# A change to a kernel

A Trainium2 kernel in Tile. Each change is traced through the code before it is run; then its result is given, and at the end why.

## The inputs

From the reference program:

~~~python
D_MODEL = 1024
BATCH = 1
SEQ = 1024
DEPTH = 1
CTX_LEN = 256
GRID_W = 64
EPS = 1e-6
ATT_HEADS = 8
ATT_KV_HEADS = 2
ATT_GROUP = ATT_HEADS // ATT_KV_HEADS
ATT_HEAD_DIM = 64
WINDOW = 128
ATT_BLOCK = 128
ROPE_BASE = 10000.0
ROPE_AXIS_DIM = ATT_HEAD_DIM // 2
ML_HEADS = 4
ML_V_DIM = 128
ML_QK_DIM = 64
ML_CHUNK = 64
ML_CONV = 3
ATT_WIDTH = ATT_HEADS * ATT_HEAD_DIM
ATT_KV_WIDTH = ATT_KV_HEADS * ATT_HEAD_DIM
ML_WIDTH = ML_HEADS * ML_V_DIM
ML_QK_WIDTH = ML_HEADS * ML_QK_DIM
ML_GATES = 4 * ML_HEADS
MIX_WIDTH = ATT_WIDTH + ML_WIDTH
FFN_HIDDEN = -(-8 * D_MODEL // (3 * 256)) * 256
COLS = (ATT_WIDTH, ATT_KV_WIDTH, ATT_KV_WIDTH, ML_QK_WIDTH, ML_QK_WIDTH, ML_WIDTH, ML_WIDTH, ML_GATES)
IN_WIDTH = sum(COLS)
SPLIT_AT = tuple(sum(COLS[:i + 1]) for i in range(len(COLS) - 1))
kernel_name = 'hymba_style_mlstm_swa_sandwich_adaln_block'
_drawn_inputs = setup_inputs
def setup_inputs(seed: int = 0) -> dict:
    key = jax.random.key(seed)
    ks = jax.random.split(key, 20)
    nrm = lambda k, shape, s: jax.random.normal(k, shape, jnp.float32) * s
    fgt = jnp.linspace(3.0, 6.0, ML_HEADS, dtype=jnp.float32)
    zh = jnp.zeros((ML_HEADS,), jnp.float32)
    gate_base = jnp.concatenate([zh, fgt, zh, fgt])
    return {
        'x': nrm(ks[0], (BATCH, SEQ, D_MODEL), 1.0),
        'c': nrm(ks[1], (BATCH, D_MODEL), 1.0),
        'ctx': nrm(ks[2], (BATCH, CTX_LEN, D_MODEL), 1.0),
        'c_ctx': nrm(ks[3], (D_MODEL,), 1.0),
        'w_ada': nrm(ks[4], (DEPTH, D_MODEL, 6 * D_MODEL), 0.5 * D_MODEL ** -0.5),
        'b_ada': nrm(ks[5], (DEPTH, 6 * D_MODEL), 0.02),
        'g_pre_mix': 1.0 + nrm(ks[6], (DEPTH, D_MODEL), 0.05),
        'w_in': nrm(ks[7], (DEPTH, D_MODEL, IN_WIDTH), D_MODEL ** -0.5),
        'w_conv_qk': nrm(ks[8], (DEPTH, ML_CONV, 2 * ML_QK_WIDTH), ML_CONV ** -0.5),
        'b_gates': gate_base[None, :] + nrm(ks[9], (DEPTH, ML_GATES), 0.1),
        'attn_sink': nrm(ks[10], (DEPTH, ATT_HEADS), 0.5),
        'g_mlstm_out': 1.0 + nrm(ks[11], (DEPTH, ML_WIDTH), 0.05),
        'w_out': nrm(ks[12], (DEPTH, MIX_WIDTH, D_MODEL), MIX_WIDTH ** -0.5),
        'g_post_mix': 1.0 + nrm(ks[13], (DEPTH, D_MODEL), 0.05),
        'g_pre_ffn': 1.0 + nrm(ks[14], (DEPTH, D_MODEL), 0.05),
        'w_ffn_in': nrm(ks[15], (DEPTH, D_MODEL, 2 * FFN_HIDDEN), D_MODEL ** -0.5),
        'w_ffn_out': nrm(ks[16], (DEPTH, FFN_HIDDEN, D_MODEL), FFN_HIDDEN ** -0.5),
        'g_post_ffn': 1.0 + nrm(ks[17], (DEPTH, D_MODEL), 0.05),
    }
def setup_inputs(seed=0):
    import zlib
    import numpy as np
    out = dict(_drawn_inputs(seed))
    spreads = {}
    factors = {'g_pre_mix': 2.849,
     'attn_sink': 64.0,
     'g_mlstm_out': 4.108,
     'g_post_mix': 3.656,
     'g_pre_ffn': 2.853,
     'g_post_ffn': 3.802}
    for name, (base, spread) in spreads.items():
        noise = np.random.default_rng([zlib.crc32(name.encode()), seed]).standard_normal(out[name].shape)
        drawn = base * np.exp(spread * noise) if base else spread * noise
        out[name] = __import__('jax').numpy.asarray(drawn.astype(out[name].dtype))
    for name, factor in factors.items():
        out[name] = (out[name] * factor).astype(out[name].dtype)
    return out
~~~

## The kernel

This version passes the check below. Parts that the changes do not touch are left out, as marked.

~~~python
from contextlib import ExitStack
import numpy as np
import concourse.bacc as bacc
import concourse.bass as bass
import concourse.tile as tile
from concourse import mybir
from concourse.bass_utils import run_bass_kernel_spmd
F32 = mybir.dt.float32
F32R = mybir.dt.float32r
AF = mybir.ActivationFunctionType
ALU = mybir.AluOpType
PSUM = bass.MemoryType.PSUM
ADD, SUB, MUL, MAX, MIN = ALU.add, ALU.subtract, ALU.mult, ALU.max, ALU.min
P = 128
D = 1024
KT = D // P
S = 1024
NT = S // P
L = 256
NC_ = L // P
H = 2816
HT = H // P
# ... lines 23 to 26 left out
CID, CUP, CLO, CSEL, CIND = 0, 128, 256, 384, 512
# ... lines 28 to 33 left out
def body(tc, x, ctx, vecs, bcv, bada, gqm, gqf, wada, ws1, ws2, wt, wout, wfi, wfo,
# ... lines 35 to 37 left out
    dma = nc.sync.dma_start
    def open_pool(name, bufs=1, side="left", space=None):
        kw = dict(name=name, bufs=bufs, reuse_waits="tile")
        if space is not None:
            kw["space"] = space
        else:
            kw["side"] = side
        p = tc.tile_pool(**kw)
        return p, p.__enter__()
    def close(p):
        p[0].__exit__(None, None, None)
    def split(hi, lo, raw):
        act.copy(hi, raw)
        dve.tensor_tensor(lo, raw, hi.bitcast(F32), SUB)
# ... lines 52 to 55 left out
    def mm3(ps, a, b, first, last, more=False):
        kw = dict(skip_group_check=more)
        pe.matmul(ps, a[0], b[0], start=first, stop=False, **kw)
        pe.matmul(ps, a[0], b[1], start=False, stop=False, **kw)
        pe.matmul(ps, a[1], b[0], start=False, stop=last, **kw)
    def bcast(ap_row, n=P):
        return ap_row.broadcast_to([n, ap_row.shape[-1]])
    def hcast(t, n=4, w=P):
        return t.rearrange("p (h o) -> p h o", o=1).broadcast_to([t.shape[0], n, w])
# ... lines 65 to 71 left out
    ones = c.tile([P, P], F32, name="ones")
    mF = c.tile([P, P], F32, name="mF")
    mB = c.tile([P, P], F32, name="mB")
    csil = c.tile([P, KT, 2], F32, name="csil")
    st = c.tile([P, 64], F32, name="st")
    scol = c.tile([P, 2, KT], F32, name="scol")
    hcol = c.tile([P, 2, KT], F32, name="hcol")
    sfc = c.tile([P, KT], F32, name="sfc")
    hfc = c.tile([P, KT], F32, name="hfc")
# ... lines 81 to 84 left out
    ident = cst[:, CID:CID + P]
# ... lines 86 to 91 left out
    gtm_d = tc.dram_tile([1, D], F32, name="gtm_d")
    rp = open_pool("R")
    def R(k, name, shape, dt=F32):
        t = rp[1].tile([P, RW], dt, name=name, tag=f"r{k}")
        n = int(np.prod(shape))
        v = t[:, 0:n]
        if len(shape) == 2:
            v = v.rearrange("p (a b) -> p a b", b=shape[1])
        elif len(shape) == 3:
            v = v.rearrange("p (a b c) -> p a b c", b=shape[1], c=shape[2])
        elif len(shape) == 4:
            v = v.rearrange("p (a b c d) -> p a b c d", b=shape[1], c=shape[2], d=shape[3])
        return v
# ... lines 105 to 116 left out
    hl = [htp[1].tile([P, 4, S], F32R, name=f"hl{i}") for i in range(2)]
# ... lines 118 to 124 left out
    a_d = tc.dram_tile([P, P], F32, name="a_d")
# ... lines 126 to 138 left out
    def rms_r(dst, ss):
        act.activation(dst, ss, AF.Sqrt, bias=epst, scale=1.0 / D)
        dve.reciprocal(dst, dst)
    def prep_a(i):
        j = i - NT
        xt = xts[i] = R(4 + i % 4, f"xt{i}", (D,))
# ... lines 145 to 150 left out
        xt = xts.pop(i)
        q, j = (0, i) if i < NT else (1, i - NT)
        hs, ls = (hh, hl) if i < NT else (ch, cl)
        tok = slice(j * P, (j + 1) * P)
        rw = hraw.pop(i)
        for b in range(2):
            pt = pa.tile([P, 4, P], F32, name="pt", tag="tp", bufs=2)
# ... lines 158 to 169 left out
        for kt in range(KT):
# ... lines 171 to 173 left out
                wh, wl = (w2_tile(p, kt // 2 % 2, f"wa{p}{sec}_{kt}")[:, 0:D] for p in "hl")
# ... lines 175 to 194 left out
        for kt in range(KT):
# ... lines 196 to 214 left out
        sl = slice((i - NT) * P, (i - NT + 1) * P)
        return ch[b][:, k, sl], cl[b][:, k, sl]
    def slab(i, n, wh, wl):
        ps = pa.tile([P, 512], F32, name="slab", tag="mm", bufs=4)
        for kt in range(KT):
# ... lines 220 to 225 left out
        ps = slab(i, 272, w1h, w1l)
# ... lines 227 to 253 left out
    def gates():
# ... lines 255 to 264 left out
        act.activation(tm, tm, AF.Ln, bias=one)
# ... lines 266 to 278 left out
        src = v[0]
        dve.tensor_copy(src[64:128, 0:128], u[64:128])
        for k in range(7):
            sh = 1 << k
            dst = cm[64:128] if k == 6 else v[(k + 1) % 2][64:128, 0:128]
            dve.tensor_tensor(dst, src[64:128, 0:128], src[64:128, sh:128 + sh], MAX)
            src = v[(k + 1) % 2]
# ... lines 286 to 302 left out
        act.activation(dc, c1, AF.Exp, bias=mc)
# ... lines 304 to 306 left out
        act.activation(win, aa, AF.Exp, bias=mc)
# ... lines 308 to 310 left out
        pt = pa.tile([P, 3, P], F32, name="pgt", tag="gx", bufs=2)
# ... lines 312 to 320 left out
    def rows_of(n, d):
        s_ = n + 2 if d == 0 else 9 - n
# ... lines 323 to 325 left out
    def ml_weights(n):
        wt_ = R(6 + n % 3, f"w{n}", (2, 4, P))
        for d in range(2):
            s_, r0 = rows_of(n, d)
# ... lines 330 to 337 left out
        ps = slab(i, 384, w2h, w2l)
# ... lines 339 to 368 left out
        ps = [pa.tile([P, 512], F32, name=f"t{j}_{i}", tag="mm", bufs=4) for i in range(3 if with_ctx else 2)]
        for kt in range(KT):
# ... lines 371 to 382 left out
    def conv(ps, w, dsts, scale):
        for seg, d in enumerate(dsts):
            n = L if seg else S
            rw = q2.tile([P, S + 2], F32, name="cr", tag="cr")
# ... lines 387 to 401 left out
    def rope(ps, dst, scale):
        a = q2.tile([P, S + 2], F32, name="ra", tag="cr")
        b = R(15, "rb", (S,))
        for i in range(2):
            sl = slice(i * 512, (i + 1) * 512)
# ... lines 407 to 411 left out
    acc = {}
# ... lines 413 to 422 left out
    def ada_rest2(sec):
        a = acc[sec]
        if sec == 2:
            gr = T(1, "gr")[0:1]
            dma(gr, gqm)
            for i in range(2):
                sl = slice(i * 512, (i + 1) * 512)
# ... lines 430 to 434 left out
        ps = pa.tile([P, KT], F32, name=f"ar{sec}", tag="gx", bufs=2)
        for kt in range(KT):
# ... lines 437 to 455 left out
    def state_step(d, s_):
# ... lines 457 to 461 left out
        kp = kps[d]
# ... lines 463 to 477 left out
    qds, qhl, prs, wo = {}, {}, {}, {}
# ... lines 479 to 490 left out
    def ml_queries(d, j):
        t = qpp[1].tile([P, NT, P], F32, name=f"qb{d}{j}", tag="qb", bufs=2)
        for hb in range(2):
            r = d * 64 + 8 + 2 * j + hb
            src = w_d[r:r + 29:4, :].rearrange("(o m) t -> o m t", o=1).broadcast_to([64, NT, P])
# ... lines 496 to 503 left out
    for j, name in enumerate(TILES):
# ... lines 505 to 508 left out
        ps = tproj(j, name in ("mk0", "mk1", "ak"))
# ... lines 510 to 514 left out
        elif name == "ak":
            kr, ks = R(6, "kr", (S,)), R(7, "ks", (S,))
# ... lines 517 to 519 left out
            th = T(0, "kth")
            for a, b, w, dst in ((kr, ks, S, slice(0, S)), (kc[:, 0:L], kc[:, L:2 * L], L, slice(S, S + L))):
# ... lines 522 to 524 left out
                for g in range(2):
                    act.copy(k2[g][0:64, dst], (b if g else a)[0:64])
                    lo = (a if g else b)[64:P]
# ... lines 528 to 542 left out
        if name == "aq3":
            close(p2)
            aqp = open_pool("attq")
# ... lines 546 to 551 left out
            pool.tensor_scalar(nsk, nsk, -1.0, 1.0, MUL, MUL)
# ... lines 553 to 555 left out
            qpp = open_pool("qb")
# ... lines 557 to 559 left out
        if 0 <= j - 3 < 9:
            s_ = j - 3
            if s_ >= 1 and s_ % 2 == 1:
                k = (s_ - 1) // 2
                cst_[k] = R(k, f"cs{k}", (2, 2, 2, 129))
            for d in range(2):
                state_step(d, s_)
    close(qpp)
    close(htp)
    close(psA)
# ... lines 570 to 576 stand in the diff
        return pb.tile([P, 4, P], F32, name="pt", tag="pt", bufs=3)
    wts, qps, hss = {}, {}, {}
    def ml_load(n):
        wts[n] = R((10, 12, 14)[n % 3], f"wl{n}", (2, 4, P))
        dma(wts[n].rearrange("p d h t -> p (d h t)"), w_dr[n])
        qps[n] = R((13, 15)[n % 2], f"qp{n}", (2, 2, P))
        for d in range(2):
            m = 7 - n if d else n
            dma(qps[n][:, d], q_dr[d, :, :, m * P:(m + 1) * P].rearrange("j p t -> p j t"))
        t = R((9, 11)[n % 2], f"hs{n}", (2, 4, P))
        dma(t[:, 1], so_d[:, :, n * P:(n + 1) * P].rearrange("h p t -> p h t"))
        hss[n] = t[:, 0], t[:, 1]
    def ml_scores(n):
        cols = slice(n * P, (n + 1) * P)
        wt_ = wts[n]
        pS = pb.tile([P, 1024], F32, name="s", tag="s", bufs=2)
        for j in range(2):
            for hb in range(2):
                r = slice(hb * 64, hb * 64 + 64)
                pe.matmul(pS[:, hb * 512 + j * P:hb * 512 + (j + 1) * P], mk[j][r, cols], mq[j][r, cols],
                          start=True, stop=True)
        for d in range(2):
            for hb in range(2):
                w = wt_[:, d, hb::2]
                dve.tensor_tensor(w, w, pS[:, hb * 512:hb * 512 + 2 * P].rearrange("p (j t) -> p j t", j=2), MUL)
    def ml_values(n, d, hb):
        wt_, qp_, hs = wts[n], qps[n], hss[n][0]
        s_, r0 = rows_of(n, d)
# ... lines 605 to 613 left out
        dve.scalar_tensor_tensor(dn, den, -1.0, dn, MUL, MAX)
        dve.reciprocal(dn, dn)
        for j in range(2):
            t = hs[:, 2 * j + hb]
            if d == 0:
                act.activation(t, pv[:, j, 0:128], AF.Copy, scale=dn[:, j:j + 1])
            else:
                dve.scalar_tensor_tensor(t, pv[:, j, 0:128], dn[:, j:j + 1], t, MUL, ADD)
    def ml_norm(n):
        hs = hss[n][0]
        sq = qa.tile([P, 4], F32, name="sq", tag="sq", bufs=2)
        for h in range(4):
            junk = qa.tile([P, P], mybir.dt.bfloat16, name="junk", tag="junk")
            act.activation(junk, hs[:, h], AF.Square, accum_out=sq[:, h:h + 1])
        act.activation(sq, sq, AF.Ln, bias=epst, scale=1.0 / 128)
        act.activation(sq, sq, AF.Exp, scale=-0.5)
        pool.tensor_tensor(hs, hs, hcast(sq), MUL)
    def ml_out(n):
        hs, so = hss.pop(n)
        pt = bank()
        for h in range(4):
            pe.transpose(pt[:, h, :], hs[:, h, :], ident)
# ... lines 636 to 642 stand in the diff
        wo[j] = h, l
    def blocks(n):
        kb0, kb1 = max(n - 1, 0), min(n + 1, NT - 1)
        return kb0, kb1, kb1 - kb0 + 1
    class Soft:
        def __init__(self, i):
            self.i = i
            self.n, self.g = items[i]
            self.pr = prs[i] = qa.tile([P, 4, PW], F32, name="pr_", tag="pr", bufs=3)
            sm = qa.tile([P, 2, 4], F32, name="sm", tag="sm", bufs=3)
            self.mn, self.l = sm[:, 0], sm[:, 1]
            pool.tensor_copy(self.pr[:, :, 0:1], nsk[:, 4 * self.g:4 * self.g + 4].rearrange("p (h o) -> p h o", o=1))
        def scores(self, h):
            n, g = self.n, self.g
            kb0, kb1, nb = blocks(n)
            w = nb * P + L
            m0 = 1 if n == 0 else 5 if n == NT - 1 else 0
            s0 = 512 - nb * P
            qh, ql = qhl[self.i]
            ps = pb.tile([P, 1024], F32, name="s", tag="s", bufs=2)
            for o, kc in ((ps[:, s0:512], slice(kb0 * P, (kb1 + 1) * P)), (ps[:, 512:512 + L], slice(S, S + L))):
                pe.matmul(o, qh[:, h, :], k2[g][:, kc], start=True, stop=False)
                pe.matmul(o, ql[:, h, :], k2[g][:, kc], start=False, stop=True)
            dve.tensor_tensor_reduce(out=self.pr[:, h, 1:w + 1], in0=ps[:, s0:s0 + w],
                                     in1=mask[:, m0:m0 + w // P].rearrange("p a b -> p (a b)"), scale=-1.0,
# ... lines 668 to 679 left out
    class Values:
# ... lines 681 to 687 left out
        def tr(self, t):
            pt = bank()
            for h in range(4):
                pe.transpose(pt[:, h, :], self.pr[:, h, 1 + t * P:1 + (t + 1) * P], ident)
            th = qa.tile([P, 4, P], F32R, name="th_", tag="pth", bufs=3)
# ... lines 693 to 695 left out
        def mm(self, t):
            vt = self.kb0 + t if t < self.nb else NT + t - self.nb
            v2 = av2[:, vt, 2 * self.g:2 * self.g + 2].rearrange("p a v -> p (a v)")
            th, tl = self.p.pop(t)
# ... lines 700 to 718 left out
    for i in range(NIT):
# ... lines 720 to 723 left out
        for k in (PLAN_ML if i < NT else PLAN).split():
# ... lines 725 to 733 left out
            elif op == "O":
                b.out()
            elif op == "A" and a:
                a.scores(n)
            elif op == "N" and a:
                a.norm(n)
            elif op == "V" and i < NT:
                ml_values(i, n // 2, n % 2)
            elif op == "x" and i < NT:
                ml_norm(i)
            elif op == "s" and i + 1 < NT:
                ml_scores(i + 1)
            elif op == "z" and 1 <= i <= NT:
                ml_out(i - 1)
            elif op == "l" and i > NT:
                wout_load(NIT - i)
    close(atp)
    close(aqp)
    close(akp)
    close(gp)
    close(vp)
    close(psB)
    psC = open_pool("psC", space=PSUM)
# ... lines 757 to 909 stand in the diff
        elif k == 2:
            s = tm_[p, "s"]
# ... lines 912 to 1096 stand in the diff
    c = np.zeros((P, NCONST), f)
    c[:, CID:CID + P] = np.eye(P, dtype=f)
    c[:, CUP:CUP + P] = np.triu(np.ones((P, P), f))
    c[:, CLO:CLO + P] = np.tril(np.ones((P, P), f))
    r = np.arange(P)
    head, slot, dr = r % 4, (r // 4) % 16, r // 64
    p = np.arange(P)
    c[:, CSEL:CSEL + P] = (head[:, None] % 2 == p[None, :] // 64)
    col = np.arange(64)
    cd, cs, cj = col // 32, (col // 2) % 16, col % 2
    c[:, CIND:CIND + 64] = ((dr[:, None] == cd) & (slot[:, None] == cs) & (head[:, None] // 2 == cj))
    tok = np.arange(S)
    inv = np.power(f(10000.0), -np.arange(16, dtype=f) / f(16)).astype(f)
    row, colp = (tok // 64).astype(f), (tok % 64).astype(f)
    cos, sin = np.zeros((P, S), f), np.zeros((P, S), f)
# ... lines 1112 to 1117 left out
def pack(i):
# ... lines 1119 to 1124 left out
    tiles = {}
# ... lines 1126 to 1141 left out
    wo = a["w_out"][0]
    wop = np.stack([np.concatenate([wo[64 * j:64 * j + 64], wo[256 + 64 * j:256 + 64 * j + 64]], 0) for j in range(4)]
# ... lines 1144 to 1165 left out
~~~

## The check

Each version is built for the chip and then run in the instruction-level simulator with its race detector on. The run must end, and the outputs must be finite and agree with the reference within bounds. A version can fail by a data race, a semaphore race, a deadlock, NaN or inf, wrong values, a read of memory that it has not written, or a refusal by the build. The simulator fills memory that was never written with NaN and refuses most reads of bytes that still belong to an earlier tile. Tile gives a tile its slot at its first write; tiles of one tag take their slots in the order in which the code first writes them, while other ready work may be reordered; a deadlock over slots is found when the kernel is built.

## Change 1, to the kernel above

~~~diff
--- before.py
+++ after.py
@@ -570,7 +570,8 @@
     psB = open_pool("psB", space=PSUM)
     pb = psB[1]
     mixp = open_pool("mix", side="right")
-    mix = [mixp[1].tile([P, 8, P], F32, name=f"mix{n}") for n in range(NT)]
+    mixt = mixp[1].tile([P, NT, 8, P], F32, name="mix")
+    mix = [mixt[:, n] for n in range(NT)]
     atp = open_pool("att")
     qa = atp[1]
     def bank():
@@ -636,7 +637,7 @@
         dve.tensor_tensor(mix[n][:, 4:8, :], pt, so, MUL)
     def wout_load(j):
         h, l = R(2 * j, f"woh{j}", (D,), F32R), R(2 * j + 1, f"wol{j}", (D,), F32R)
-        raw = R(2 * j - 1, f"wor{j}", (D,)) if j else qc.tile([P, D], F32, name="wor0", tag="xt2", bufs=3)
+        raw = R(2 * j - 1, f"wor{j}", (D,)) if j else prp[1].tile([P, 2, D], F32, name="wor0", tag="wr", bufs=2)[:, 0]
         dma(raw, wout[j])
         act.copy(h, raw)
         (pool if j else dve).tensor_tensor(l, raw, h.bitcast(F32), SUB)
@@ -757,153 +758,214 @@
     pc = psC[1]
     prp = open_pool("pre")
     h2p = open_pool("h2")
-    bh = {x: [h2p[1].tile([P, 4, 512], F32R, name=f"b{x}{p}") for p in "hl"] for x in ("11", "21", "22")}
+    bh = {x: [h2p[1].tile([P, 4, 512], F32R, name=f"b{x}{p}", tag=f"b{x}{p}") for p in "hl"] for x in ("11", "21", "22")}
     pC = open_pool("pC")
     qc = pC[1]
-    GTm = qc.tile([P, D], F32, name="GTm")
     x1_d = tc.dram_tile([S, D], F32, name="x1_d")
     a_d = tc.dram_tile([HT, P, S], F32, name="a_d2")
+    s_d = tc.dram_tile([HT, P, S], F32, name="s_d")
+    NJ = HT // 2
+    tb_d = tc.dram_tile([NJ, P, 4, 512], F32, name="tb_d")
+    hid = [i // 2 + NJ * (i % 2) for i in range(HT)]
     wout_load(0)
-    dma(GTm, bcast(gtm_d))
-    def sub(out, a, b, eng=None):
-        (eng or dve).tensor_tensor(out, a, b, SUB)
-    def add(out, a, b, eng=None):
-        (eng or dve).tensor_tensor(out, a, b, ADD)
-    wops = {}
+    order = tc.manual_schedule()
+    order.__enter__()
+    def sub(out, a, b):
+        dve.tensor_tensor(out, a, b, SUB)
+    def add(out, a, b):
+        dve.tensor_tensor(out, a, b, ADD)
+    wops, raws, xts2, mhl, ops_, hx = {}, {}, {}, {}, {}, {}
+    def wload(p):
+        raws[p] = prp[1].tile([P, 2, KT, P], F32, name=f"wr{p}", tag="wr", bufs=2)
+        for h in range(2):
+            dma(raws[p][:, h], wfi[hid[p], h])
     def wgate(p, raw):
         w = prp[1].tile([P, 2, KT, P], F32R, name=f"wg{p}", tag="wg", bufs=3)
         split(w[:, 0], w[:, 1], raw)
         wops[p] = {"11": w[:, :, 0:4], "12": w[:, :, 4:8]}
-    def outproj(n):
-        ps = pc.tile([P, D], F32, name="op", tag="op", bufs=2)
-        xt = qc.tile([P, D], F32, name="xt2", tag="xt2", bufs=3)
-        dma(xt, x[n * P:(n + 1) * P])
-        for hf in (1, 0):
-            mh = qc.tile([P, 4, P], F32R, name="mh", tag="mh", bufs=2)
-            ml = qc.tile([P, 4, P], F32R, name="ml", tag="mlo", bufs=2)
-            split(mh, ml, mix[n][:, 4 * hf:4 * hf + 4, :])
-            for k in range(4):
-                j = 4 * hf + k
-                for i in range(2):
-                    sl = slice(i * 512, (i + 1) * 512)
-                    mm3(ps[:, sl], (mh[:, k], ml[:, k]), (wo[j][0][:, sl], wo[j][1][:, sl]), j == 4, j == 3)
-        return ps, xt
-    def outpost(n, ps, xt):
-        ss, r1, s2, r2 = (st[:, 20 + 4 * n + i:21 + 4 * n + i] for i in range(4))
-        t = qc.tile([P, D], F32, name="t2", tag="tmp", bufs=3)
-        act.activation(t, ps, AF.Square, accum_out=ss)
+    def wq4(p):
+        r = raws[p]
+        return r[:, 0, 0:4], r[:, 0, 4:8], r[:, 1, 0:4], r[:, 1, 4:8]
+    def wsum(p, x):
+        a11, a12, a21, a22 = wq4(p)
+        if x == "S3":
+            sub(a11, a11, a21)
+        elif x == "S1":
+            add(a21, a21, a22)
+        elif x == "S2":
+            sub(a22, a22, a11)
+        else:
+            sub(a12, a12, a22)
+    def xload(n):
+        t = xts2[n] = qc.tile([P, D], F32, name="xt2", tag="xt2", bufs=3)
+        dma(t, x[n * P:(n + 1) * P])
+    def mixsplit(n, hf):
+        h = qc.tile([P, 4, P], F32R, name="mh", tag="mh", bufs=2)
+        l = qc.tile([P, 4, P], F32R, name="ml", tag="mlo", bufs=2)
+        split(h, l, mix[n][:, 4 * hf:4 * hf + 4, :])
+        mhl[n, hf] = h, l
+    def omm(n, hf, ks):
+        if hf and 0 in ks:
+            ops_[n] = pc.tile([P, D], F32, name="op", tag="op", bufs=2)
+        h, l = mhl[n, hf]
+        for k in ks:
+            j = 4 * hf + k
+            for i in range(2):
+                sl = slice(i * 512, (i + 1) * 512)
+                mm3(ops_[n][:, sl], (h[:, k], l[:, k]), (wo[j][0][:, sl], wo[j][1][:, sl]), j == 4, j == 3)
+    def ocol(n):
+        return [st[:, 20 + 4 * n + i:21 + 4 * n + i] for i in range(4)]
+    def opost1(n):
+        ss, r1, _, _ = ocol(n)
+        t = hx[n] = qc.tile([P, D], F32, name="t2", tag="tmp", bufs=2)
+        act.activation(t, ops_[n], AF.Square, accum_out=ss)
         rms_r(r1, ss)
-        dve.scalar_tensor_tensor(t, ps, r1, GTm, MUL, MUL)
-        dve.tensor_tensor(xt, xt, t, ADD)
-        dma(x1_d[n * P:(n + 1) * P], xt)
-        act.activation(t, xt, AF.Square, accum_out=s2)
+        dve.scalar_tensor_tensor(t, ops_[n], r1, GTm, MUL, MUL)
+        add(xts2[n], xts2[n], t)
+    def opost2(n):
+        _, _, s2, r2 = ocol(n)
+        act.activation(hx[n], xts2[n], AF.Square, accum_out=s2)
         rms_r(r2, s2)
-        act.activation(t, xt, AF.Copy, scale=r2)
-        return t
-    rb, rt = {}, {}
-    def outtr(n, t):
-        half, i = n // 4, n % 4
-        tok = slice(i * P, (i + 1) * P)
-        r = mixp[1].tile([P, 2, 4, P], F32, name=f"rq{n}", tag=f"mix{n}")
-        (rt if half else rb)[i] = r
-        raws = []
+        act.activation(hx[n], xts2[n], AF.Copy, scale=r2)
+    def xstore(n):
+        dma(x1_d[n * P:(n + 1) * P], xts2[n])
+    def otr(n):
         for b in range(2):
-            pt = pc.tile([P, 4, P], F32, name="ptc", tag="tp", bufs=2)
+            pt = hx[n, b] = pc.tile([P, 4, P], F32, name="ptc", tag="tp", bufs=2)
             for k in range(4):
                 kk = 4 * b + k
-                pe.transpose(pt[:, k, :], t[:, kk * P:(kk + 1) * P], ident)
-            sl = slice(4 * b, 4 * b + 4)
-            rw = qc.tile([P, 4, P], F32, name="h2w", tag="h2w", bufs=2) if half else r[:, b]
-            dve.tensor_tensor(rw, pt, hcast(sfc[:, sl]), MUL)
-            dve.tensor_tensor(rw, rw, hcast(hfc[:, sl]), ADD)
-            if (half, b) != (1, 0):
-                o = bh[f"{b + 1}{half + 1}"]
-                split(o[0][:, :, tok], o[1][:, :, tok], rw)
-            raws.append(rw)
-        if half:
-            e = dve if i == 3 else pool
-            q11, q21 = rb[i][:, 0], rb[i][:, 1]
-            q12, q22 = raws
-            t1, t3 = r[:, 0], r[:, 1]
-            sub(t3, q22, q12, e)
-            sub(t1, q12, q11, e)
-            add(q11, t3, q11, e)
-            sub(q21, q21, q11, e)
+                pe.transpose(pt[:, k, :], hx[n][:, kk * P:(kk + 1) * P], ident)
+    def omod(n):
+        for kk in range(KT):
+            act.activation(mix[n][:, kk], hx[n, kk // 4][:, kk % 4], AF.Identity, scale=sfc[:, kk:kk + 1],
+                           bias=hfc[:, kk:kk + 1])
+    def bsplit(n, b):
+        half, i = n // 4, n % 4
+        o = bh[f"{b + 1}{half + 1}"]
+        tok = slice(i * P, (i + 1) * P)
+        split(o[0][:, :, tok], o[1][:, :, tok], mix[n][:, 4 * b:4 * b + 4])
+    def tsums(i):
+        q11, q21, q12, q22 = (mix[n][:, 4 * b:4 * b + 4] for n in (i, 4 + i) for b in range(2))
+        sub(q22, q22, q12)
+        sub(q12, q12, q11)
+        add(q11, q22, q11)
+        sub(q21, q21, q11)
+    def h2parts(n, step):
+        if n < 4:
+            bsplit(n, step)
+        elif step == 0:
+            bsplit(n, 1)
+        else:
+            tsums(n - 4)
     def mm_fi(ps, w, b, first):
         for k in range(4):
             mm3(ps, (w[:, 0, k], w[:, 1, k]), b[k], first and k == 0, k == 3, more=not first)
     def bop(x):
         return [(bh[x][0][:, k], bh[x][1][:, k]) for k in range(4)]
     xv, zb, tm_ = {}, {}, {}
-    def banks(p):
+    def fi1(p):
         if p == 2:
             xv[p] = [pc.tile([P, 512], F32, name=f"x2_{i}", tag="fp", bufs=2) for i in range(2)]
         else:
             t = pc.tile([P, D], F32, name=f"xv{p}", tag="op", bufs=2)
             xv[p] = [t[:, 0:512], t[:, 512:D]]
-    def fi1(p):
-        banks(p)
         mm_fi(xv[p][0], wops[p]["11"], bop("11"), True)
     def fi2(p):
         mm_fi(xv[p][1], wops[p]["12"], bop("21"), True)
-    ts = {}
+    th = {}
+    TSRC = {"T2": (8, 0, 0), "T1": (12, 4, 0), "T3": (0, 4, 4), "T4": (4, 0, 4)}
+    def tsplit(x, kp, i0, i1):
+        slot, n0, k0 = TSRC[x]
+        if (x, kp) not in th:
+            th[x, kp] = [R(slot + 2 * kp + p, f"t{x}{p}{kp}", (2, 512), F32R) for p in range(2)]
+        src = mixt[:, n0 + i0:n0 + i1, k0 + 2 * kp:k0 + 2 * kp + 2, :].rearrange("p i k t -> p k i t")
+        hi, lo = (o[:, :, i0 * P:i1 * P].rearrange("p k (i t) -> p k i t", t=P) for o in th[x, kp])
+        act.copy(hi, src)
+        dve.tensor_tensor(lo, src, hi.bitcast(F32), SUB)
+    def top(x):
+        return [(th[x, k // 2][0][:, k % 2], th[x, k // 2][1][:, k % 2]) for k in range(4)]
+    xload(0)
+    mixsplit(0, 1)
+    GTm = qc.tile([P, D], F32, name="GTm")
+    dma(GTm, bcast(gtm_d))
+    xload(1)
+    wload(0)
     for n in range(NT):
-        o = outproj(n)
-        if n >= 2:
-            outtr(n - 2, ts.pop(n - 2))
-        ts[n] = outpost(n, *o)
-        if n in (3, 4, 5):
-            raw = qc.tile([P, KT, P], F32, name="prr", tag="xt2", bufs=3)
-            dma(raw, wfi[n - 3, 0])
-            wgate(n - 3, raw)
-    outtr(NT - 2, ts.pop(NT - 2))
-    for p in range(3):
-        fi1(p)
-        fi2(p)
-        if p == 0:
-            outtr(NT - 1, ts.pop(NT - 1))
+        omm(n, 1, range(4))
+        if n:
+            opost1(n - 1)
+        mixsplit(n, 0)
+        if n > 1:
+            h2parts(n - 2, 0)
+        if n:
+            opost2(n - 1)
+            xstore(n - 1)
+        if n == 1:
+            wload(1)
+        if n == 5:
+            g2 = qc.tile([P, KT, P], F32, name="g2", tag="xt2", bufs=3)
+            dma(g2, wfi[hid[2], 0])
+        elif n < 7:
+            xload(n + 2 if n < 5 else n + 1)
+        if n > 1:
+            h2parts(n - 2, 1)
+        omm(n, 0, range(2))
+        if n + 1 < NT:
+            mixsplit(n + 1, 1)
+        if n:
+            otr(n - 1)
+            omod(n - 1)
+        omm(n, 0, range(2, 4))
+        if n in (3, 4):
+            wgate(n - 3, raws[n - 3][:, 0])
+        if n == 6:
+            wgate(2, g2)
+        if n == 5:
+            for x_ in ("S3", "S1"):
+                wsum(0, x_)
+        if n == 7:
+            for x_ in ("T2", "T1"):
+                for kp in range(2):
+                    tsplit(x_, kp, 0, 2)
+    N1 = NT - 1
+    fi1(0)
+    opost1(N1)
+    h2parts(N1 - 1, 0)
+    opost2(N1)
+    h2parts(N1 - 1, 1)
+    fi2(0)
+    xstore(N1)
+    fi1(1)
+    otr(N1)
     close(pC)
-    th = {}
-    def tsplit(x, slot, src):
-        th[x] = [[R(slot + 2 * kp + p, f"t{x}{p}{kp}", (2, 512), F32R) for p in range(2)] for kp in range(2)]
-        for i in range(4):
-            for kp in range(2):
-                split(*(th[x][kp][p][:, :, i * P:(i + 1) * P] for p in range(2)), src(i)[:, 2 * kp:2 * kp + 2])
-    for x, slot, src in (("T2", 8, lambda i: rb[i][:, 0]), ("T1", 12, lambda i: rt[i][:, 0]),
-                         ("T3", 0, lambda i: rt[i][:, 1]), ("T4", 4, lambda i: rb[i][:, 1])):
-        tsplit(x, slot, src)
-    def top(x):
-        return [(th[x][k // 2][0][:, k % 2], th[x][k // 2][1][:, k % 2]) for k in range(4)]
-    close(mixp)
-    gtp = open_pool("gt", side="right")
-    gacc = gtp[1].tile([P, D], F32, name="gacc")
     wq = open_pool("wq")
     qw = wq[1]
-    def wprep(p):
-        raw = qw.tile([P, 2, KT, P], F32, name=f"wr{p}", tag="wr", bufs=2)
-        for h in range(2):
-            dma(raw[:, h], wfi[p, h])
-        if p >= 3:
-            wgate(p, raw[:, 0])
-        a11, a12, a21, a22 = raw[:, 0, 0:4], raw[:, 0, 4:8], raw[:, 1, 0:4], raw[:, 1, 4:8]
-        sm = qw.tile([P, 4, 4, P], F32, name=f"sm{p}", tag="sm")
-        s3, s2, s1, s4 = (sm[:, i] for i in range(4))
-        sub(s3, a11, a21, pool)
-        sub(s2, a22, s3, pool)
-        add(s1, a21, a22, pool)
-        sub(s4, a12, s2, pool)
-        for x, src, nb in (("S2", s2, 2), ("S1", s1, 2), ("S3", s3, 1), ("22", a22, 1), ("S4", s4, 1)):
-            w = qw.tile([P, 2, 4, P], F32R, name=f"w{x}_{p}", tag=f"w{x}", bufs=nb)
-            split(w[:, 0], w[:, 1], src)
-            wops[p][x] = w
+    def wop(p, x):
+        w = qw.tile([P, 2, 4, P], F32R, name=f"w{x}_{p}", tag=f"w{x}", bufs=2 if x == "22" else 1)
+        split(w[:, 0], w[:, 1], wq4(p)[{"S3": 0, "S4": 1, "S1": 2, "S2": 3, "22": 3}[x]])
+        wops[p][x] = w
     def tmp(p, x):
-        t = qw.tile([P, 512], F32, name=f"e{x}{p}", tag=f"e{x}", bufs=2)
-        tm_[p, x] = t
-        return t
-    def fi_step(p, k):
+        tm_[p, x] = qw.tile([P, 512], F32, name=f"e{x}{p}", tag=f"e{x}", bufs=2 if x == "s" else 1)
+        return tm_[p, x]
+    def fm(p, k):
         w = wops[p]
-        if k in (1, 2) and p >= 3:
-            (fi1 if k == 1 else fi2)(p)
+        if k == 1:
+            return fi1(p)
+        if k == 2:
+            return fi2(p)
+        X = xv[p][0]
+        if k == 6:
+            mm_fi(X, w["S2"], top("T2"), False)
+        elif k == 5:
+            zb[p] = pc.tile([P, 4, P], F32, name=f"z{p}", tag="tp", bufs=2).rearrange("p a b -> p (a b)")
+            mm_fi(zb[p], w["S1"], top("T1"), True)
+        elif k == 7:
+            mm_fi(X, w["S3"], top("T3"), False)
+        elif k == 4:
+            mm_fi(X, w["22"], top("T4"), False)
+        else:
+            mm_fi(zb[p], w["S4"], bop("22"), False)
+    def fpost(p, k):
         X, V_ = xv[p]
         if k == 1:
             act.copy(tmp(p, "s"), X)
@@ -912,185 +974,386 @@
             add(s, s, V_)
             act.activation(s, s, AF.Silu)
         elif k == 6:
-            mm_fi(X, w["S2"], top("T2"), False)
             act.copy(tmp(p, "u"), X)
-        elif k == 5:
-            zb[p] = pc.tile([P, 4, P], F32, name=f"z{p}", tag="tp", bufs=2).rearrange("p a b -> p (a b)")
-            mm_fi(zb[p], w["S1"], top("T1"), True)
         elif k == 7:
-            mm_fi(X, w["S3"], top("T3"), False)
             v = tmp(p, "v")
             act.copy(v, X)
             add(v, v, zb[p])
         elif k == 4:
-            mm_fi(X, w["22"], top("T4"), False)
-            tm_[p, "a"] = qw.tile([P, S], F32, name=f"a{p}", tag="a", bufs=2)
+            tm_[p, "a"] = gtp[1].tile([P, S], F32, name=f"a{p}", tag="a", bufs=3)
             dve.tensor_tensor(tm_[p, "a"][:, 0:512], tm_[p, "s"], X, MUL)
         elif k == 3:
-            mm_fi(zb[p], w["S4"], bop("22"), False)
-            u, a = tm_[p, "u"], tm_[p, "a"]
+            u = tm_[p, "u"]
             add(u, u, zb[p])
             act.activation(u, u, AF.Silu)
-            dve.tensor_tensor(a[:, 512:S], u, tm_[p, "v"], MUL)
-            dma(a_d[p], a)
-    def gtf_part(kt):
-        if kt == 0:
-            pool.memset(gacc, 0.0)
-            dma(gacc[0:1], bada[:, 5 * D:6 * D])
-        if kt < KT:
-            t = gtp[1].tile([P, D], F32, name=f"wf{kt}", tag="wf")
-            dma(t, wada[kt * P:(kt + 1) * P, 5 * D:6 * D])
-            dve.scalar_tensor_tensor(gacc, t, csil[:, kt, 0:1], gacc, MUL, ADD)
-        if kt == KT:
-            g = gtp[1].tile([P, D], F32, name="gqf", tag="wf")
-            dma(g, bcast(gqf))
-            for i in range(2):
-                sl = slice(i * 512, (i + 1) * 512)
-                ps = pc.tile([P, 512], F32, name=f"gtf{i}", tag="fp", bufs=2)
-                pe.matmul(ps, ones, gacc[:, sl], start=True, stop=True)
-                dve.tensor_tensor(gacc[:, sl], ps, g[:, sl], MUL)
-    seq = [(p, k) for p in range(3) for k in (1, 2)]
-    seq += [(0, 6), (0, 5), (0, 7), (1, 6), (0, 4), (0, 3), (1, 5), (1, 7), (2, 6), (1, 4), (1, 3), (2, 5), (2, 7),
-            (3, 1), (2, 4), (2, 3)]
-    for p in range(3, HT):
-        seq += [(p, 2), (p, 6), (p, 5), (p, 7)] + ([(p + 1, 1)] if p + 1 < HT else []) + [(p, 4), (p, 3)]
-    wprep(0)
-    for p, k in seq:
-        if k == 6 and p + 1 < HT:
-            wprep(p + 1)
-        fi_step(p, k)
-        if k == 3 and 4 <= p <= 4 + KT:
-            gtf_part(p - 4)
-    GTf = gacc
+    def fpost3(p):
+        dve.tensor_tensor(tm_[p, "a"][:, 512:S], tm_[p, "u"], tm_[p, "v"], MUL)
+    def astore(p):
+        if p % 2:
+            dma(a_d[hid[p]], tm_[p, "a"])
+        else:
+            dma(a_d[hid[p], :, 0:512], tm_[p, "a"][:, 0:512])
+    def aq4(j):
+        a1, a2 = tm_[2 * j, "a"], tm_[2 * j + 1, "a"]
+        return a1[:, 0:512], a1[:, 512:S], a2[:, 0:512], a2[:, 512:S]
+    def ssums_a(j):
+        a11, a21, a12, a22 = aq4(j)
+        sub(a11, a11, a21)
+        add(a21, a21, a22)
+    def ssums_b(j):
+        a11, a21, a12, a22 = aq4(j)
+        sub(a22, a22, a11)
+        sub(a12, a12, a22)
+    def sstore(j):
+        for i in range(2):
+            dma(s_d[hid[2 * j + i]], tm_[2 * j + i, "a"])
+    bt = {}
+    def bload(j):
+        t = bt[j] = gtp[1].tile([P, 4, 512], F32, name=f"bt{j}", tag="bt")
+        dma(t[:, 2], wfo[j, :, 0:512])
+        dma(t[:, 1], wfo[j, :, 512:D])
+        dma(t[:, 3], wfo[j + NJ, :, 0:512])
+        dma(t[:, 0], wfo[j + NJ, :, 512:D])
+    def bsums(j, step):
+        b22, b12, b11, b21 = (bt[j][:, i] for i in range(4))
+        if step == 0:
+            sub(b22, b22, b12)
+            sub(b12, b12, b11)
+        elif step == 1:
+            add(b11, b22, b11)
+        else:
+            sub(b21, b21, b11)
+    gt = {}
+    def gload(k):
+        if k == 0:
+            gt["acc"] = gtp[1].tile([P, D], F32, name="gacc")
+            pool.memset(gt["acc"], 0.0)
+            dma(gt["acc"][0:1], bada[:, 5 * D:6 * D])
+        t = gt[k] = gtp[1].tile([P, D], F32, name=f"wf{k}", tag="wf")
+        dma(t, wada[k * P:(k + 1) * P, 5 * D:6 * D] if k < KT else bcast(gqf))
+    def gacc(k):
+        if k < KT:
+            dve.scalar_tensor_tensor(gt["acc"], gt[k], csil[:, k, 0:1], gt["acc"], MUL, ADD)
+            return
+        for i in range(2):
+            sl = slice(i * 512, (i + 1) * 512)
+            ps = pc.tile([P, 512], F32, name=f"gtf{i}", tag="fp", bufs=2)
+            pe.matmul(ps, ones, gt["acc"][:, sl], start=True, stop=True)
+            gt["p", i] = ps
+    def gmul():
+        for i in range(2):
+            sl = slice(i * 512, (i + 1) * 512)
+            dve.tensor_tensor(gt["acc"][:, sl], gt["p", i], gt[KT][:, sl], MUL)
+    def tsp(x, i0, i1):
+        for kp in range(2):
+            tsplit(x, kp, i0, i1)
+    def wsums(p, xs="S3 S1 S2 S4"):
+        for x in xs.split():
+            wsum(p, x)
+    fpost(0, 1)
+    wop(0, "22")
+    wsums(0, "S2 S4")
+    tsp("T2", 2, 3)
+    omod(N1)
+    fi2(1)
+    wop(0, "S2")
+    h2parts(N1, 0)
+    h2parts(N1, 1)
+    fi1(2)
+    tsp("T2", 3, 4)
+    tsp("T1", 2, 4)
+    wop(0, "S1")
+    fpost(1, 1)
+    fm(0, 6)
+    tsp("T3", 0, 4)
+    wop(0, "S3")
+    fm(0, 5)
+    fpost(0, 6)
+    fpost(0, 2)
+    fm(0, 7)
+    tsp("T4", 0, 4)
+    close(mixp)
+    gtp = open_pool("gt", side="right")
+    wop(1, "22")
+    fm(2, 2)
+    fpost(0, 7)
+    wop(0, "S4")
+    wload(2)
+    wsums(1)
+    fm(0, 4)
+    wop(1, "S2")
+    wop(1, "S1")
+    fm(0, 3)
+    fpost(0, 4)
+    wop(1, "S3")
+    fm(1, 6)
+    fpost(0, 3)
+    wop(1, "S4")
+    fpost3(0)
+    wload(3)
+    fpost(2, 1)
+    fm(1, 5)
+    fpost(1, 6)
+    fpost(1, 2)
+    astore(0)
+    fm(1, 7)
+    wop(2, "22")
+    wgate(3, raws[3][:, 0])
+    fm(3, 1)
+    fpost(1, 7)
+    wsums(2)
+    fm(1, 4)
+    wop(2, "S2")
+    fm(1, 3)
+    fpost(1, 4)
+    wop(2, "S1")
+    fm(2, 6)
+    fpost(1, 3)
+    wop(2, "S3")
+    fpost3(1)
+    wop(2, "S4")
+    wload(4)
+    fpost(3, 1)
+    fm(2, 5)
+    fpost(2, 6)
+    fpost(2, 2)
+    astore(1)
+    fm(2, 7)
+    wop(3, "22")
+    fm(3, 2)
+    fpost(2, 7)
+    wsums(3)
+    fm(2, 4)
+    ssums_a(0)
+    ssums_b(0)
+    wop(3, "S2")
+    fm(2, 3)
+    fpost(2, 4)
+    wop(3, "S1")
+    fm(3, 6)
+    fpost(2, 3)
+    wop(3, "S3")
+    fpost3(2)
+    wop(3, "S4")
+    sstore(0)
+    wload(5)
+    fm(3, 5)
+    fpost(3, 6)
+    fpost(3, 2)
+    astore(2)
+    wgate(4, raws[4][:, 0])
+    fm(3, 7)
+    wop(4, "22")
+    fm(4, 1)
+    fpost(3, 7)
+    wsums(4)
+    fm(3, 4)
+    wop(4, "S2")
+    fpost(4, 1)
+    fm(3, 3)
+    fpost(3, 4)
+    wop(4, "S1")
+    wop(4, "S3")
+    wgate(5, raws[5][:, 0])
+    wop(5, "22")
+    NQ = 7 * NJ
+    fraw, fopd = {}, {}
+    def fsrc(q):
+        s_, j = q // NJ + 1, q % NJ
+        lo, hi = slice(0, 512), slice(512, D)
+        a = {1: a_d[j][:, lo], 2: a_d[j + NJ][:, lo], 3: s_d[j][:, hi], 4: s_d[j + NJ][:, hi], 5: s_d[j][:, lo],
+             6: s_d[j + NJ][:, lo], 7: a_d[j + NJ][:, hi]}[s_]
+        b = {1: wfo[j][:, lo], 2: wfo[j + NJ][:, lo], 3: tb_d[j][:, 1], 4: tb_d[j][:, 2], 5: tb_d[j][:, 0],
+             6: wfo[j + NJ][:, hi], 7: tb_d[j][:, 3]}[s_]
+        return a, b
+    def fload(r):
+        if 2 * r >= NQ:
+            return
+        pool_, tag, n = ((prp, "wr", 2), (prp, "wr", 2), (gtp, "bt", 1), (h2p, "b22h", 1))[r % 4]
+        t = pool_[1].tile([P, 2, 2, 512], F32, name=f"fr{r}", tag=tag, bufs=n)
+        for i in range(2):
+            if 2 * r + i < NQ:
+                fraw[2 * r + i] = t[:, i].rearrange("p a b -> p (a b)")
+                for k, s_ in enumerate(fsrc(2 * r + i)):
+                    dma(t[:, i, k], s_)
+    def fop(q):
+        if q >= NQ:
+            return
+        pool_, tag, n = ([(prp, "wg", 3)] * 3 + [(h2p, x, 1) for x in ("b11h", "b11l", "b21h", "b21l")])[q % 7]
+        o = pool_[1].tile([P, 2, D], F32R, name=f"fo{q}", tag=tag, bufs=n)
+        split(o[:, 0], o[:, 1], fraw.pop(q))
+        fopd[q] = o
+        if q % 2:
+            fload(q // 2 + 4)
+    def fmm(bk, q, m, last):
+        s_, j = q // NJ + 1, q % NJ
+        fresh = s_ in (1, 2, 3)
+        o = fopd[q]
+        t = slice(m * P, (m + 1) * P)
+        mm3(bk[m], (o[:, 0, t], o[:, 1, t]), (o[:, 0, 512:D], o[:, 1, 512:D]), fresh and j == 0, last, more=not fresh)
+    X4, Y4 = [], []
+    def fstep(q):
+        for m in range(4):
+            fmm(X4 if q // NJ + 1 not in (2, 3, 6) else Y4, q, m, False)
+    LAST = HT - 1
+    for p in range(4, HT):
+        j, k = p - 5, p - 5
+        end = p == LAST
+        fm(p, 2)
+        fpost(p - 1, 3)
+        wop(p, "S4")
+        fpost3(p - 1)
+        if p + 2 < HT:
+            wload(p + 2)
+        else:
+            fload(p + 2 - HT)
+        if p < LAST:
+            wsum(p + 1, "S3")
+        if p % 2 and p > 4:
+            sstore(p // 2 - 1)
+        if 0 <= j < NJ:
+            bload(j)
+        if k - 1 == KT:
+            gmul()
+        fm(p, 6)
+        fpost(p, 2)
+        if p < LAST:
+            wsums(p + 1, "S1 S2 S4")
+        astore(p - 1)
+        fm(p, 5)
+        fpost(p, 6)
+        if p < LAST:
+            wop(p + 1, "S2")
+        if p % 2 == 0:
+            ssums_a(p // 2 - 1)
+        if 0 <= k <= KT:
+            gload(k)
+        if p == HT - 2:
+            fload(2)
+        if end:
+            fop(1)
+        fm(p, 7)
+        if p < LAST:
+            wop(p + 1, "S1")
+        if 0 <= j < NJ:
+            bsums(j, 0)
+        if not end:
+            fm(p + 1, 1)
+        else:
+            X4 += [pc.tile([P, 512], F32, name=f"fx{i}", tag="fp", bufs=2) for i in range(2)]
+            t = pc.tile([P, D], F32, name="fx2", tag="op", bufs=2)
+            X4 += [t[:, 0:512], t[:, 512:D]]
+            fstep(0)
+        fpost(p, 7)
+        if p < LAST:
+            wop(p + 1, "S3")
+        if 0 <= j < NJ:
+            bsums(j, 1)
+        if end:
+            fop(2)
+        fm(p, 4)
+        if not end:
+            fpost(p + 1, 1)
+        if 0 <= j < NJ:
+            bsums(j, 2)
+        if 0 <= k <= KT:
+            gacc(k)
+        if p % 2 == 0:
+            ssums_b(p // 2 - 1)
+        if end:
+            fop(3)
+        fm(p, 3)
+        fpost(p, 4)
+        if p + 2 < HT:
+            wgate(p + 2, raws[p + 2][:, 0])
+            wop(p + 2, "22")
+        elif not end:
+            fop(0)
+        if 0 <= j < NJ:
+            dma(tb_d[j], bt[j])
+    GTf = gt["acc"]
+    sv, uv, vv, cv = ([t[:, i] for k in s_ for t in [R(k, f"{n}{k}", (2, 512))] for i in range(2)]
+                      for n, s_ in (("s", (8, 9)), ("u", (10, 11)), ("v", (12, 13)), ("c", (14, 15))))
+    xres, later = {}, []
+    def fcol(n):
+        return [st[:, 20 + 4 * n + i:21 + 4 * n + i] for i in range(3)]
+    def half_done(n, c_, src, dst):
+        act.activation(qw.tile([P, 512], F32, name="jk", tag="es", bufs=2), src, AF.Square, accum_out=fcol(n)[c_])
+        dve.tensor_tensor(dst, src, GTf[:, c_ * 512:(c_ + 1) * 512], MUL)
+    def x1load(n):
+        xres[n] = R(n, f"xr{n}", (2, 512))
+        dma(xres[n].rearrange("p a b -> p (a b)"), x1_d[n * P:(n + 1) * P])
+    def row_done(n, parts):
+        s0, s1_, r = fcol(n)
+        dve.tensor_tensor(r, s0, s1_, ADD)
+        rms_r(r, r)
+        for c_, t in enumerate(parts):
+            dve.scalar_tensor_tensor(t, t, r, xres[n][:, c_], MUL, ADD)
+            dma(out[n * P:(n + 1) * P, c_ * 512:(c_ + 1) * 512], t)
+    def spost(s_, m):
+        s, u, v = sv[m], uv[m], vv[m]
+        if s_ == 1:
+            act.copy(s, X4[m])
+        elif s_ == 2:
+            add(s, s, Y4[m])
+            later.append(lambda: half_done(m, 0, s, s))
+        elif s_ == 4:
+            act.copy(u, X4[m])
+        elif s_ == 5:
+            act.copy(v, X4[m])
+            add(v, v, Y4[m])
+            later.append(lambda: half_done(4 + m, 1, v, v))
+        elif s_ == 6:
+            add(u, u, Y4[m])
+            later.append(lambda: (half_done(m, 1, u, u), row_done(m, (s, u))))
+        elif s_ == 7:
+            half_done(4 + m, 0, X4[m], cv[m])
+            row_done(4 + m, (cv[m], v))
+    LA = 4
+    for s_ in range(1, 8):
+        q0 = (s_ - 1) * NJ
+        KL = 4 if s_ == 7 else 2
+        if s_ == 2:
+            t = pc.tile([P, D], F32, name="fy0", tag="op", bufs=2)
+            Y4 += [t[:, 0:512], t[:, 512:D]]
+            Y4 += [pc.tile([P, 4, P], F32, name=f"fy{i}", tag="tp", bufs=2).rearrange("p a b -> p (a b)")
+                   for i in range(2)]
+        for j in range(NJ - KL):
+            q = q0 + j
+            fop(q + LA) if q else None
+            if q:
+                fstep(q)
+            if q == 0:
+                fpost(LAST, 3)
+                fop(4)
+                fpost3(LAST)
+                fload(3)
+            if q == 1:
+                astore(LAST)
+            if q == 4:
+                ssums_a(NJ - 1)
+            if q == 5:
+                ssums_b(NJ - 1)
+            if q == 7:
+                sstore(NJ - 1)
+            if s_ == 5 and j < 8:
+                x1load(j)
+            if later:
+                later.pop(0)()
+        for j in range(NJ - KL, NJ):
+            fop(q0 + j + LA)
+        bk = Y4 if s_ in (2, 3, 6) else X4
+        for m in range(4):
+            for j in range(NJ - KL, NJ):
+                fmm(bk, q0 + j, m, j == NJ - 1)
+            spost(s_, m)
+    order.__exit__(None, None, None)
+    close(gtp)
     close(wq)
     close(h2p)
     close(prp)
     close(rp)
     close(psC)
-    psD = open_pool("psD", space=PSUM)
-    ff = [psD[1].tile([P, 512], F32, name=f"ff{i}", tag=f"ff{i}") for i in range(8)]
-    pF = open_pool("pF")
-    qf = pF[1]
-    NJ = HT // 2
-    fo = {x: [qf.tile([P, 512], F32, name=f"f{x}_{j}", tag=f"{x}_{j}") for j in range(NJ)]
-          for x in ("b12", "a21", "b21", "a12")}
-    sv, uv, vv = (qf.tile([P, 4, 512], F32, name=n, tag=n) for n in ("sv", "uv", "vv"))
-    def ftmp(x, j, bufs=3):
-        return qf.tile([P, 512], F32, name=f"{x}{j}", tag=x, bufs=bufs)
-    fo |= {x: [qf.tile([P, 512], F32, name=f"f{x}_{j}", tag=f"{x}_{j}") for j in range(NJ)] for x in ("b11", "a11")}
-    def la(t, r, k, j):
-        dma(t, a_d[j + NJ * (k - 1), :, (r - 1) * 512:r * 512])
-        return t
-    def lb(t, k, c_, j):
-        dma(t, wfo[j + NJ * (k - 1), :, (c_ - 1) * 512:c_ * 512])
-        return t
-    fbanks = [[ff[i] for i in (6, 7, 2, 3)], [ff[i] for i in (4, 0, 1, 5)]]
-    X4, Y4 = fbanks
-    def fsrc(stage, j):
-        f = {x: fo[x][j] for x in fo}
-        if stage == 1:
-            return la(f["a11"], 1, 1, j), lb(f["b11"], 1, 1, j)
-        if stage == 2:
-            return la(f["a12"], 1, 2, j), lb(f["b21"], 2, 1, j)
-        if stage == 3:
-            la(f["a21"], 2, 1, j)
-            a22 = la(ftmp("ax", j), 2, 2, j)
-            lb(f["b12"], 1, 2, j)
-            s1, t1 = ftmp("sx", j, 2), ftmp("tx", j, 2)
-            add(s1, f["a21"], a22)
-            sub(t1, f["b12"], f["b11"])
-            sub(f["a11"], f["a11"], f["a21"], pool)
-            sub(f["a21"], a22, f["a11"], pool)
-            return s1, t1
-        if stage == 4:
-            b22 = lb(ftmp("bx", j), 2, 2, j)
-            sub(f["b12"], b22, f["b12"], pool)
-            add(f["b11"], f["b12"], f["b11"])
-            sub(f["b21"], f["b21"], f["b11"], pool)
-            return f["a21"], f["b11"]
-        if stage == 5:
-            return f["a11"], f["b12"]
-        if stage == 6:
-            sub(f["a12"], f["a12"], f["a21"], pool)
-            return f["a12"], lb(ftmp("bx", f"r{j}"), 2, 2, j)
-        return la(ftmp("ax", f"r{j}"), 2, 2, j), f["b21"]
-    spare = [f"a11_{j}" for j in range(NJ)] + [f"b12_{j}" for j in range(8, NJ)] + [f"b11_{j}" for j in range(8, NJ)]
-    def fops(stage, j):
-        a, b = fsrc(stage, j)
-        if stage == 7 and j >= NJ - 4:
-            q = 4 * (j - NJ + 4)
-            o = [qf.tile([P, 512], F32R, name=f"o{j}_{i}", tag=spare[q + i]) for i in range(4)]
-        else:
-            t = qf.tile([P, 4, 512], F32R, name=f"o{stage}_{j}", tag="o", bufs=3)
-            o = [t[:, i] for i in range(4)]
-        split(o[0], o[1], a)
-        split(o[2], o[3], b)
-        return o
-    def mm_fo(ps, o, m, first, last, fresh):
-        t = slice(m * P, (m + 1) * P)
-        mm3(ps, (o[0][:, t], o[1][:, t]), (o[2], o[3]), first, last, more=not fresh)
-    def fcol(n):
-        return (st[:, 20 + 4 * n + i:21 + 4 * n + i] for i in range(3))
-    def half_done(n, c_, src, dst):
-        j = qf.tile([P, 512], mybir.dt.bfloat16, name="jk", tag="jk", bufs=2)
-        act.activation(j, src, AF.Square, accum_out=list(fcol(n))[c_])
-        dve.tensor_tensor(dst, src, GTf[:, c_ * 512:(c_ + 1) * 512], MUL)
-    xres = {}
-    def xload(n):
-        b = "b11" if n < 4 else "b12"
-        for c_ in range(2):
-            t = xres[n, c_] = qf.tile([P, 512], F32, name=f"xr{n}_{c_}", tag=f"{b}_{2 * (n % 4) + c_}")
-            dma(t, x1_d[n * P:(n + 1) * P, c_ * 512:(c_ + 1) * 512])
-    def row_done(n, parts):
-        s0, s1_, r = fcol(n)
-        dve.tensor_tensor(r, s0, s1_, ADD)
-        rms_r(r, r)
-        for c_, t in enumerate(parts):
-            dve.scalar_tensor_tensor(t, t, r, xres[n, c_], MUL, ADD)
-            dma(out[n * P:(n + 1) * P, c_ * 512:(c_ + 1) * 512], t)
-    cl_ = {}
-    for stage in range(1, 8):
-        bk = Y4 if stage in (2, 3, 6) else X4
-        first = stage in (1, 2, 3)
-        KL = 4 if stage == 7 else 2
-        if stage == 6:
-            for n in range(4):
-                xload(n)
-        if stage == 7:
-            for n in range(4, 8):
-                xload(n)
-            cl_["c21"] = qf.tile([P, 4, 512], F32, name="c21", tag="sv")
-        for j in range(NJ - KL):
-            o = fops(stage, j)
-            for m in range(4):
-                mm_fo(bk[m], o, m, first and j == 0, False, first)
-        os_ = [fops(stage, j) for j in range(NJ - KL, NJ)]
-        for m in range(4):
-            for k in range(KL):
-                mm_fo(bk[m], os_[k], m, False, k == KL - 1, first)
-            s, u, v = sv[:, m], uv[:, m], vv[:, m]
-            if stage == 1:
-                act.copy(s, X4[m])
-            elif stage == 2:
-                add(s, s, Y4[m])
-                half_done(m, 0, s, s)
-            elif stage == 4:
-                act.copy(u, X4[m])
-            elif stage == 5:
-                act.copy(v, X4[m])
-                add(v, v, Y4[m])
-                half_done(4 + m, 1, v, v)
-            elif stage == 6:
-                add(u, u, Y4[m])
-                half_done(m, 1, u, u)
-                row_done(m, (s, u))
-            elif stage == 7:
-                y = cl_["c21"][:, m]
-                half_done(4 + m, 0, X4[m], y)
-                row_done(4 + m, (y, v))
-    close(pF)
-    close(gtp)
-    close(psD)
     close(cp)
 def _consts():
     f = np.float32
~~~

### Trace

1. The diff in order.
- `mix`: eight tiles become one, `mixt` [P, NT, 8, P], with `mix[n]` as slices.
- `wor0`: moves from `qc` tag `xt2` to `prp` tag `wr`.
- `bh` tiles get explicit tags; new DRAM tiles `s_d`, `tb_d`; `hid` permutes the hidden tiles.
- `tc.manual_schedule()` brackets the rest.
- Out-projection is split into `xload`, `mixsplit`, `omm`, `opost1/2`, `otr`, `omod`, `h2parts`. Tags `xt2`, `mh`, `mlo`, `tmp`; PSUM `op`, `tp`.
- FFN-in becomes an explicit list over `wr`, `wg`, `wS*`, `w22`, `e*`, `a`, `bt`, `wf`; PSUM `op`, `fp`, `tp`.
- FFN-out loses `psD`/`pF`. It uses `fload`, `fop`, `fstep`, `spost` on old tags and R slots.

2. Space. In the new `pC` phase, `prp` 24+16, `h2` 48, `mix` 32 and `pC` 4+12+4+4+8=32 give 152 KiB.
In the `wq` phase `wq` is 16+8+4+2+2=32, so 40+48+32+32=152 KiB. `gtp` is 12+8+4+4=28, below `mix`.
The old `wq` phase was 24+48+(16+8+8+8+4+4+4+12+8=72)+8=152. The peak equals one that already fits, and nothing else grows.
PSUM: `op` 2×2 banks, `fp` 2, `tp` 2, eight in all.

3. With code order fixed, a slot deadlock needs a first write placed before the last access of the tile it replaces. `xt2` has 3 buffers, in order x0..x6, `g2`, x7. At n, `xload(n + 2)` follows `xstore(n - 1)`, which frees x(n-1). `g2` (n=5) needs x4, stored at n=5; x7 (n=6) needs x5, stored at n=6. `mh`: `mixsplit(n + 1, 1)` needs (n,1), consumed by `omm(n, 1, range(4))` above it. `ops_[n]` needs `opost1(n-2)`, issued in trip n-1. No cycle here.

4. Is `mix[n]` overwritten too early? `omod(n - 1)` runs in trip n; both halves of `mix[n-1]` were split by trip n-1. `h2parts(n - 2)` follows `omod(n-2)`. `tsums` subtracts in place: q22-q12=T3, q12-q11=T1, T3+q11=T2, q21-T2=T4, the removed formulas. `TSRC` gives T2 (0,0), T1 (4,0), T3 (4,4), T4 (0,4), matching those locations.
At n=7 `tsplit(x_, kp, 0, 2)` needs `tsums(0)` (n=6) and `tsums(1)` (n=7, before it). Rows 2 and 3 are split after `h2parts(N1 - 1, 1)` and `h2parts(N1, 1)`.
R slots 8..15 held `wo[4..7]`, last read by `omm(7, 1, ...)`; slots 0..7 are taken for T3/T4 after all `omm`.

5. Operand legality. `tsplit` views are [P, 2, i, 128], three free dims. The Trainium skill's vector operand page gives `tensor_tensor` three 3-D patterns, with partitions apart, so this fits. `omod` uses [P,1] scale and bias on ScalarE reading PSUM; its axis is right, since after the transpose features are partitions.

6. PSUM reuse. `xv0` takes the slot of `ops_6`, read by `opost1(6)` at n=7; `xv1` follows `opost1(N1)`. `fm(3, 1)` follows `fpost(0, 4)`; `fm(4, 1)` follows `fpost(1, 4)`; in the loop `fm(p + 1, 1)` needs xv(p-1), read by `fpost(p-1, 4)` in the trip before. `z2` follows `fpost(0, 3)`, `z3` follows `fpost(1, 3)`, and `z5` follows `fpost(3, 3)` in trip 4. `fx` takes `fp` after `gmul` at p=14; `fx2` replaces xv20; `fy` comes after `fpost(LAST, 3)`. All close.

7. Does a read see a later partial sum? X is copied by `fpost(p, 6)` before `fm(p, 7)`, and by `fpost(p, 7)` before `fm(p, 4)`. `fpost(p, 7)` reads `zb` before `fm(p, 3)` adds S4. This holds for p=0 (`fm(0,7)`, `fm(2,2)`, `fpost(0,7)`, `fm(0,4)`), p=2, p=3 and the loop. `start` clears one whole bank, and X and V lie in different banks.

8. Weights. `wsum` in place: S3 and S1 at n=5 follow `wgate(0, ...)` at n=3; `wop(0, "22")` reads a22 before S2 overwrites it. For p=1..3 `wop(p,"22")` precedes `wsums(p)`; in the loop `wop(p + 2, "22")` ends trip p and the sums come in trip p+1. `wload(p + 2)` follows `wop(p, "S4")`, the last read of `raws[p]`. One-buffer `wS2/S1/S3/S4` are written after `fm` 6/5/7/3 of the previous p. `wg(p+2)` needs wg(p-1), used by `fm(p-1, 2)`.

9. The `a` tag has 3 buffers. a3 needs a0: `sstore(0)` precedes `fpost(3, 4)`. At p=5 `sstore(1)` precedes `fpost(5, 4)`, freeing a2. `ssums_a(1)` at p=4 follows `astore(3)`, so the raw values are stored first. `eu`/`ev`: `fpost3(p-1)` precedes `fpost(p, 6)`. The last pair: `fpost3(LAST)` q=0, `astore` q=1, sums q=4 and 5, `sstore` q=7; `s_d` for j=10 is first needed at q=32.

10. FFN-out data. `hid` puts p=2j at j and p=2j+1 at j+NJ. `s_d[j]` holds S3|S1 and `s_d[j+NJ]` S4|S2; `fsrc` reads S1 hi, S2 hi, S3 lo, S4 lo. Even `astore` omits the high half, and `fsrc` reads only `a_d[j]` lo. `tb_d` rows are T3, T1, T2, T4; stages 3, 4, 5, 7 read 1, 2, 0, 3. All match the old stages.

11. FFN-out slots. `fop(q+4)` replaces fo(q-3), already multiplied; in the tail fop(q+5) replaces fo(q-2). `fload(q // 2 + 4)` follows the split of both halves of tile r-4. `fload(2)` at p=20 takes `bt`, idle since p=15; `fload(3)` takes `b22h` after `fm(21, 3)`; `fop(3)` takes `b11h` after `fm(21, 1)`. `fload(4)` at `fop(1)` follows `fload(1)`. r reaches 38 at q=69, covering q=76.

12. Stage tails: `later` gets 4 entries after stages 2, 5 and 6, and 9, 9 and 7 trips pop them. `x1load` runs in stage 5 on R slots 0..7, past T3/T4, before `row_done`. X4/Y4 assignment is unchanged; stages 1, 2, 3 start fresh. Stage 3's clear of Y4 follows the `add(s, s, Y4[m])` reads.

13. Weighing: no fault found. The riskiest new access is the in-place `a` reuse, closed by `sstore(0)` before `fpost(3, 4)`, with `tsplit` next. The unseen parts are `manual_schedule` itself and the left-out writers of `mix[n]`. The forecast is a pass.

Verdict before the run: it passes the check (chance of passing: 77 in 100).

### Result

The version passed the check. It also gave the right result on a Trainium2 chip.

## Why change 1 passed

A near version deadlocked:

~~~text
DeadlockException: Deadlock detected!
Tile g2_5438 (needed by I-5439, InstDMACopy from kernel.py::920) is waiting for a slot of tag 'xt2' of pool 'pC' (bufs=3); all of that tag's slots are held by xt2_5198, xt2_5290, xt2_5385.
If the tiles on a line above must be live at the same time, raise bufs= for their tag or give some of them another tag.
  line 1424, in kernel: with tile.TileContext(nc, schedule_with_timeline_sim=True) as tc:
~~~

From that version to this one:

~~~diff
--- before.py
+++ after.py
@@ -903,6 +903,9 @@
         if n == 1:
             wload(1)
-        if n + 2 < NT:
-            xload(n + 2)
+        if n == 5:
+            g2 = qc.tile([P, KT, P], F32, name="g2", tag="xt2", bufs=3)
+            dma(g2, wfi[hid[2], 0])
+        elif n < 7:
+            xload(n + 2 if n < 5 else n + 1)
         if n > 1:
             h2parts(n - 2, 1)
@@ -916,9 +919,7 @@
         if n in (3, 4):
             wgate(n - 3, raws[n - 3][:, 0])
-        if n == 4:
-            g2 = qc.tile([P, KT, P], F32, name="g2", tag="xt2", bufs=3)
-            dma(g2, wfi[hid[2], 0])
+        if n == 6:
+            wgate(2, g2)
         if n == 5:
-            wgate(2, g2)
             for x_ in ("S3", "S1"):
                 wsum(0, x_)
@@ -1209,8 +1210,8 @@
         if p < LAST:
             wsum(p + 1, "S3")
-        if 0 <= j - 1 < NJ:
-            dma(tb_d[j - 1], bt[j - 1])
         if p % 2 and p > 4:
             sstore(p // 2 - 1)
+        if 0 <= j < NJ:
+            bload(j)
         if k - 1 == KT:
             gmul()
@@ -1269,6 +1270,6 @@
         elif not end:
             fop(0)
-        if 0 <= j + 1 < NJ:
-            bload(j + 1)
+        if 0 <= j < NJ:
+            dma(tb_d[j], bt[j])
     GTf = gt["acc"]
     sv, uv, vv, cv = ([t[:, i] for k in s_ for t in [R(k, f"{n}{k}", (2, 512))] for i in range(2)]
~~~

Under `order = tc.manual_schedule()` the xt2 tag is the place that the message names: `bufs=3`, with x tiles and `g2` sharing the slots. A slot returns only after its tile's last access, here `xstore`. In this version `g2` is first written at n=5, after `xstore(n - 1)` has released x4. Tile x7 comes at n=6, after `xstore(5)`. So no first write stands in front of the access that frees its slot.

The near version ran `xload(n + 2)` in every trip with `n + 2 < NT` and filled `g2` late in trip 4. By then x4, x5 and x6 likely held the three slots, since x3 was stored in that trip and x4 waits for `xstore(4)` in trip 5. The message says `g2_5438` waits for an xt2 slot, with three xt2 tiles holding them; it does not print their row numbers. The rule, that a tile with `bufs=3` waits for a slot to come free, comes from the message. That the code order could not move round the wait is likely, from `manual_schedule`.

The other two hunks close a second cycle of the same kind. `bt` has one buffer. Formerly `bload(j + 1)` ended a trip, while `bt[j]` was stored only in the next trip. Now load, sums and `dma(tb_d[j], bt[j])` share one trip. No message shows that cycle: not run.

The trace in hindsight. The forecast was right. Step 3 decided it: it lists the xt2 order "x0..x6, g2, x7" and finds x4 and x5 stored before they are replaced, which is the place where the near version failed. No step's conclusion is false. Step 9's "first needed at q=32" is loose: q=32 is the multiply, while the load that reads `s_d` for j=10 is `fload(16)`, issued by `fop(25)` in the tail of stage 2, which is still after `sstore` at q=7. The trace never walked the one-buffer `bt` tag trip by trip; step 11 only notes it idle since p=15. The lines do close it. Step 3's fixed code order rests on `manual_schedule`, whose body is not printed, and step 5's "with partitions apart" is not stated on the vector operand page; the Trainium skill's SBUF page supports it, since it takes an operand's partitions from dim 0 alone and makes every later dim an element step. The pass settles that the build accepts these operands and finds no slot cycle; the right result on the chip was reported as well.

To carry over. When a kernel moves to a hand-written order and another tile borrows a rotating tag, list that tag's first writes in code order and check that the last access of the tile `bufs` places earlier stands above each one; do the same for one-buffer tags reloaded in a loop.
